# A change to a kernel

A Trainium2 kernel in raw Bass. Each change is traced through the code before it is run; then its result is given, and at the end why.

## The inputs

From the reference program:

~~~python
D_MODEL = 1024
BATCH = 1
SEQ = 256
DEPTH = 2
N_MIXERS = 2
N_MLSTM = (DEPTH + 1) // 2
N_HGRN = DEPTH // 2
CHUNK = 64
M_HEADS = 8
M_DV = D_MODEL // M_HEADS
M_DQK = M_DV // 2
M_QK = M_HEADS * M_DQK
M_V = M_HEADS * M_DV
M_PROJ = 2 * M_QK + 2 * M_V + 2 * M_HEADS
CONV_K = 4
IGATE_CAP = 15.0
HG_EXPAND = 128
HG_HEADS = D_MODEL // HG_EXPAND
HG_DK = HG_EXPAND
HG_DV = D_MODEL // HG_HEADS
HG_PROJ = 2 * HG_HEADS * HG_DK + 2 * D_MODEL
D_FF = 2816
N_EXPERTS = 8
TOP_K = 2
D_FF_EXPERT = D_FF // 2
EPS = 1e-6
NEG = -1e30
F_FLOOR = 1e-30
DEPTH_2 = 1
MEM_LEN = 256
MOBA_HEADS = 8
MOBA_HEAD_DIM = 64
MOBA_BLOCK = 256
MOBA_TOPK = 3
FOX_HEADS = 8
FOX_HEAD_DIM = 64
MEM_HEADS = 4
MEM_HEAD_DIM = 128
Q_BLOCK = 128
ROPE_THETA = 500000.0
ROPE_FRACTION_DIV = 4
N_BRANCHES = 3
D_FF_2 = ((-((-8 * D_MODEL) // 3)) + 255) // 256 * 256
NORM_EPS = 1e-6
MOBA_WIDTH = MOBA_HEADS * MOBA_HEAD_DIM
FOX_WIDTH = FOX_HEADS * FOX_HEAD_DIM
MEM_WIDTH = MEM_HEADS * MEM_HEAD_DIM
def setup_inputs(seed=0):
    out = dict(first_inputs(seed))
    for name, value in second_inputs(seed + 1).items():
        if name != "x":
            out[name + "_2"] = value
    return out
def setup_inputs(seed=0):
    import zlib
    import numpy as np
    out = dict(_drawn_inputs(seed))
    spreads = {}
    factors = {'norm1_w': 3.685,
     'norm2_w': 2.859,
     'm_i_bias': 8.0,
     'm_conv_b': 8.0,
     'm_norm_w': 6.537,
     'h_norm_w': 4.588,
     'g_q_moba_2': 4.199,
     'g_k_moba_2': 5.651,
     'g_q_fox_2': 4.697,
     'g_k_fox_2': 4.615,
     'g_q_mem_2': 8.0,
     'g_k_mem_2': 8.0,
     'g_mem_2': 5.847,
     'b_forget_2': 32.272}
    for name, (base, spread) in spreads.items():
        noise = np.random.default_rng([zlib.crc32(name.encode()), seed]).standard_normal(out[name].shape)
        drawn = base * np.exp(spread * noise) if base else spread * noise
        out[name] = jnp.asarray(drawn.astype(out[name].dtype))
    for name, factor in factors.items():
        out[name] = (out[name] * factor).astype(out[name].dtype)
    return out
~~~

## The kernel

This version passes the check below. Parts that the changes do not touch are left out, as marked.

~~~python
from contextlib import ExitStack
import numpy as np
import concourse.bass as bass
from concourse import mybir
SEQ, D = 256, 1024
KT = D // 128
TT = SEQ // 128
M_HEADS, M_DQK, M_DV = 8, 64, 128
M_QK, M_V = M_HEADS * M_DQK, M_HEADS * M_DV
H_HEADS, H_D = 8, 128
D_FF, N_EXPERTS = 2816, 8
D_GROUP = D_FF // 2
# ... lines 13 to 18 left out
N_RAW, N_HL = 3, 3
N_RAW_E = 6
UNIT = 2048
LEVELS = 7
V_NORM1, V_NORM2, V_C, V_CONVW, V_CONVB, V_MNORM, V_LB, V_HNORM, V_GMIX, V_GMEM, V_GFFN = \
    0, 16, 32, 40, 72, 80, 88, 96, 104, 112, 120
C_ID, C_CAUSAL, C_CAUSALT, C_COS, C_SIN, C_FOX, C_RANK, C_LEVEL = 0, 128, 256, 384, 400, 416, 434, 448
# ... lines 26 to 32 left out
PAIR_HEADS = 2 + 2 + 1 + 2 + 2 + 1 + 2 + 1
PAIR_FFN = PAIR_HEADS + 2 + 1 + 2 + 2
PAIR_LEVELS = PAIR_FFN + 16 + 2 + 2
PAIR_MOE = PAIR_LEVELS + 2 + 2 + 1 + 2 + 1 + 2
E_PAIRS = 16
HALF_PAIRS = 16
# ... lines 39 to 63 left out
FEATURE_TPS = (2, 4, 6, 8, 10, 12, 20, 22)
QK_TPS = FEATURE_TPS[-2] - 7
FEATURE_PAIRS = (2, PAIR_HEADS + 1, PAIR_FFN - 1, PAIR_LEVELS - 1,
# ... lines 67 to 72 left out
assert M_STREAM.count("a") == 12 and M_STREAM.count("w") == 14
def m_bank_s(h):
    return 2 * (h % 2)
def m_bank_o(h):
    return 4 + h % 2
def t_bank_s(gh):
# ... lines 79 to 85 stand in the diff
          (17, 1): ((1, "c"), (1, "g"))}
H_STEPS = tuple(step for at in sorted(H_PLAN) for step in H_PLAN[at])
H_ADA = (2, 3, 4, 5, 9, 10, 13, 15)
# ... lines 89 to 91 left out
assert len(H_ADA) == len(FFN_ADA) == 8
def h_unit_bank(j):
    return 2 * ((PAIR_LEVELS + j % 2) % 4)
def h_step_bank(n):
    return 2 * ((PAIR_LEVELS + 2 + n % 2) % 4)
def shape_constants():
# ... lines 98 to 103 left out
    half = rot // 2
# ... lines 105 to 122 left out
def build(nc, t, out):
    fp, fr, bf, i32 = mybir.dt.float32, mybir.dt.float32r, mybir.dt.bfloat16, mybir.dt.int32
    ALU, ACT, AX = mybir.AluOpType, mybir.ActivationFunctionType, mybir.AxisListType
    ctx = ExitStack()
    with ctx:
# ... lines 128 to 130 left out
        def sem(name):
            return ctx.enter_context(nc.semaphore(name))
        raw = sb("raw", [128, N_RAW, UNIT])
        whi = sb("whi", [128, N_HL, UNIT], fr)
        wlo = sb("wlo", [128, N_HL, UNIT], fr)
        X = sb("X", [128, TT, D])
        AHL = sb("AHL", [128, KT, 2, SEQ], fr)
        AH, AL = AHL[:, :, 0, :], AHL[:, :, 1, :]
# ... lines 139 to 141 left out
        GB = sb("GB", [128, 2, D])
# ... lines 143 to 146 left out
        vec = sb("vec", [128, 128])
        adab = sb("adab", [128, 96])
        mod = sb("mod", [128, 4, KT])
# ... lines 150 to 154 left out
        with ExitStack() as plain:
            AF = plain.enter_context(nc.sbuf_tensor("AF", [128, KT, SEQ], fp))
            TS = plain.enter_context(nc.sbuf_tensor("TS", [128, TT, D], fp))
# ... lines 158 to 163 left out
        ps = ctx.enter_context(nc.psum_tensor("ps", [128, 8, 512], fp))
# ... lines 165 to 177 left out
        scl = col[:, 224:232]
# ... lines 179 to 187 left out
        w_hi, w_lo = sem("w_hi"), sem("w_lo")
        w_used = sem("w_used")
        ada_used = sem("ada_used")
        ada_sum, gate_in, late_gate = sem("ada_sum"), sem("gate_in"), sem("late_gate")
        ps_free = sem("ps_free")
# ... lines 193 to 199 left out
        cleared, ones_set, consts_set = sem("cleared"), sem("ones_set"), sem("consts_set")
        rows_t, vec_set, cond_set = sem("rows_t"), sem("vec_set"), sem("cond_set")
        x_ready, x_part, tile_used, f_high = sem("x_ready"), sem("x_part"), sem("tile_used"), sem("f_high")
        sq_done = sem("sq_done")
        ts_ready, tp_done, a_ready = sem("ts_ready"), sem("tp_done"), sem("a_ready")
# ... lines 205 to 209 left out
        m_sc, m_exp, m_pt, m_o, heads_done = (sem("m_sc"), sem("m_exp"), sem("m_pt"), sem("m_o"), sem("heads_done"))
        h_act, h_vec, f_set, u_free = sem("h_act"), sem("h_vec"), sem("f_set"), sem("u_free")
        l_kq, l_mm, l_free = sem("l_kq"), sem("l_mm"), [sem("l_free0"), sem("l_free1")]
# ... lines 213 to 218 stand in the diff
        tokens_set, crowd_set = sem("tokens_set"), sem("crowd_set")
        pick_set, place_tp, place_set = sem("pick_set"), sem("place_tp"), sem("place_set")
        e_gather, e_high, e_in = sem("e_gather"), sem("e_high"), sem("e_in")
# ... lines 222 to 246 left out
        def h_decay(j, c):
# ... lines 248 to 250 left out
            base = 2048 - (4096 >> j)
# ... lines 252 to 290 left out
        class Walk:
# ... lines 292 to 309 left out
            def next_unit(self):
                u, h = self.unit, self.hl
                self.unit, self.hl = u + 1, (h + 1) % N_HL
                return u, h
            def next_pair(self):
                p, b = self.pair, self.pb
                self.pair, self.pb = p + 1, (b + 1) % 4
                return p, 2 * b
            def after_groups(self, n, pairs=8, hidden=0):
                w = Walk()
                w.slot, w.hl, w.pb, w.ada, w.depth = self.slot, self.hl, self.pb, self.ada, self.depth
                w.uses = [c + n * (18 // self.depth) for c in self.uses]
                w.unit, w.pair = self.unit + n * 18, self.pair + n * pairs
                w.hidden = self.hidden + n * hidden
                w.free_at = {(w.slot + k) % w.depth: (w_lo, w.unit - w.depth + k + 1) for k in range(w.depth)}
                return w
# ... lines 326 to 330 left out
        LEAD = 2
# ... lines 332 to 336 left out
        def _(sp):
# ... lines 338 to 366 left out
            def group(w, wg, wu, wd, side=lambda j: None):
                for c, (c0, n) in enumerate(COLS):
                    t_unit(w, wg, c0, n)
                    side(2 * c)
                    t_unit(w, wu, c0, n)
                    side(2 * c + 1)
                for c in range(2):
                    for n, (k0, nk) in enumerate(KS):
                        m_unit(w, wd, k0, nk, 512 * c)
                        side(12 + 3 * c + n)
# ... lines 377 to 384 left out
            def half(w, names, e, side=lambda j: None):
# ... lines 386 to 454 left out
            with sp.Fori(0, 2) as e:
                half(w.after_groups(e), ("w_gate_2", "w_up_2", "w_down_2"), e)
# ... lines 457 to 463 left out
        @block.gpsimd
        def _(pool):
# ... lines 466 to 472 stand in the diff
        @block.scalar
        def _(act):
            steps = [0]
            def link(ins):
                steps[0] += 1
                ins.then_inc(act_step, 1)
                act.wait_ge(act_step, steps[0])
# ... lines 480 to 494 left out
            def hi(w, n=UNIT):
# ... lines 496 to 499 left out
                act.activation(whi[:, h, 0:n], w.at[s][:, 0:n], ACT.Copy).then_inc(w_hi, 1)
# ... lines 501 to 507 left out
            def root(n, c0=0):
# ... lines 509 to 511 left out
            halves_set = [0]
            def second_half(scale, shift=None, split=True):
                n = halves_set[0]
                halves_set[0] += 1
                act.wait_ge(tp_done, FEATURE_TPS[n])
                bank = 2 * (FEATURE_PAIRS[n] % 4)
                for k in range(4):
                    src = ps[:, bank + k // 2, SEQ * (k % 2):SEQ * (k % 2) + SEQ]
                    if shift is None:
                        ins = act.activation(AF[:, 4 + k, :], src, ACT.Identity, scale=scale[:, 4 + k:5 + k])
                    else:
                        ins = act.activation(AF[:, 4 + k, :], src, ACT.Identity, bias=shift[:, 4 + k:5 + k],
                                             scale=scale[:, 4 + k:5 + k])
                if split:
# ... lines 526 to 531 stand in the diff
                for q in qs:
                    act.wait_ge(tp_done, FEATURE_TPS[n] - 1 + q)
                    bank = 2 * ((FEATURE_PAIRS[n] - 1 + q) % 4)
                    for k in range(4):
                        kk = 4 * q + k
                        act.activation(AH[:, kk, :], ps[:, bank + k // 2, SEQ * (k % 2):SEQ * (k % 2) + SEQ], ACT.Identity,
                                       scale=scale if isinstance(scale, float) else scale[:, kk:kk + 1]).then_inc(f_high, 1)
# ... lines 539 to 543 left out
            def first_squares(n):
                act.activation(idle_col, idle_col, ACT.Sqrt)
                act.wait_ge(x_part, 3 * n + 1)
# ... lines 547 to 549 left out
            def second_squares(n):
                for i in range(TT):
                    act.wait_ge(x_part, 3 * n + 2 + i)
# ... lines 553 to 555 left out
            def group(w, side=lambda j: None, begin=0):
                first_unit, first_pb, done = w.unit - begin, w.pb, w.hidden
                def silu(c):
                    act.wait_ge(w_used, first_unit + 2 * c + 2)
                    at_least(act, hid_done, done + c - 1)
                    n, bank = 2 * COLS[c][1], 2 * ((first_pb + c) % 4)
                    act.activation(sil[:, c % 2, 0:n], ps[:, bank, 0:n], ACT.Silu).then_inc(silu_done, 1)
                for j in range(begin, 18):
                    hi(w, JOBS[j])
                    side(j)
                    if 3 <= j <= 13 and j % 2:
                        silu((j - 3) // 2)
                w.hidden = done + 6
                for _ in range(8):
                    w.next_pair()
            def group_halves(w, n_done):
                first_unit, first_pair, done = w.unit - LEAD, w.pb, 6 * n_done + 12
                def low_half(out, c, up):
                    f = COLS[c][1] // 128
                    bank = 2 * ((first_pair + 2 * c + up) % 4)
                    act.wait_ge(w_used, first_unit + 2 * c + 1 + up)
# ... lines 577 to 603 left out
            def memory_high(bank, q):
                for k in range(4):
                    kk = 4 * q + k
                    ins = act.activation(AH[:, kk, :], ps[:, bank + k // 2, SEQ * (k % 2):SEQ * (k % 2) + SEQ], ACT.Identity,
                                         scale=vec[:, V_GMEM + kk:V_GMEM + kk + 1])
# ... lines 609 to 618 left out
            def expert(v, e, tiles, last=False):
                first = v.unit - LEAD
                banks = [2 * ((v.pb + i) % 4) for i in range(E_PAIRS)]
# ... lines 622 to 660 left out
            def two_experts(v, e, last=False):
                first = v.unit - LEAD
                banks = [2 * ((v.pb + i) % 4) for i in range(E_PAIRS_2)]
# ... lines 664 to 731 left out
            for k in (6, 7):
                ins = act.activation(AF[:, k, :], ps[:, 2 * FEATURE_PAIRS[0] + 1, SEQ * (k - 6):SEQ * (k - 5)], ACT.Identity,
                                     bias=mod[:, 0, k:k + 1], scale=scl[:, k:k + 1])
# ... lines 735 to 745 left out
            act.activation(rows[:, 3, :], rows[:, 3, :], ACT.Ln, bias=1.0).then_inc(g_act, 1)
            take(M_BEFORE[6:7])
            act.wait_ge(g_vec, 2)
            act.activation(rows[:, 7, :], rows[:, 7, :], ACT.Exp, scale=-1.0).then_inc(g_act, 1)
# ... lines 750 to 754 left out
            def values_out(c):
                act.wait_ge(w_used, 6 + 2 * c)
# ... lines 757 to 762 left out
                act.sem_inc(ps_free, 1)
# ... lines 764 to 766 left out
            def output_gate(c):
                act.wait_ge(w_used, 10 + 2 * c)
                act.activation(og[:, :, 512 * c:512 * c + 512], ps[:, 6:8, :], ACT.Tanh, scale=0.5).then_inc(ogs_set, 1)
                act.wait_ge(ogs_set, c + 1)
                act.sem_inc(ps_free, 1)
# ... lines 772 to 781 left out
            for slot in range(M_HEADS + 1):
                if slot in (3, 7):
                    output_gate(slot // 4)
                if slot < M_HEADS:
# ... lines 786 to 790 left out
                    act.activation(em[:, h % 2, 256:384], ps[:, bank, 256:384], ACT.Exp, bias=gcol[:, 1, h:h + 1],
                                   scale=-1.0).then_inc(m_exp, 1)
# ... lines 793 to 811 left out
            for j in range(LEAD):
                hi(w)
# ... lines 814 to 820 stand in the diff
            late += [(wsm[:, :, c0:c0 + 8], w_in2[:, :, F_LOGIT:F_LOGIT + 8]) for c0 in (48, 80)]
            late += [(bias8[r0:r0 + 8, 3:4], t["b_forget_2"].rearrange("o h -> h o")) for r0 in (0, 32)]
            late += [(gains[:, A_D * j:A_D * (j + 1)], t[name].to_broadcast([128, A_D]))
                     for j, name in enumerate(("g_q_moba_2", "g_k_moba_2", "g_q_fox_2", "g_k_fox_2"))]
            late += [(gains[:, 4 * A_D + C_D * j:4 * A_D + C_D * (j + 1)], t[name].to_broadcast([128, C_D]))
                     for j, name in enumerate(("g_q_mem_2", "g_k_mem_2"))]
# ... lines 827 to 830 left out
            group(w, late_parameter, LEAD)
            w.next_pair(), w.next_pair()
# ... lines 833 to 835 left out
            group(w, skip_ada, LEAD)
            w.shallow()
            act.wait_ge(h_vec, 1)
            act.activation(lbc[:, 0:8], lbc[:, 0:8], ACT.Exp).then_inc(h_act, 1)
            hi(w)
# ... lines 841 to 847 stand in the diff
                hi(w)
                if u in H_ADA:
                    skip_raw(w, 1)
            def h_unit_pair(j):
                act.wait_ge(w_used, h_first + 2 * j + 2)
                bank = h_unit_bank(j)
                return ps[:, bank:bank + 2, :]
            def forget_out(c):
                src = h_unit_pair(2 * c)
                cut = slice(1024 * c, 1024 * c + 1024)
                if c == 0:
                    act.wait_ge(l_mm, H_STEPS.index((0, "c")) + 1)
                act.activation(flatA[:, cut].rearrange("p (b n) -> p b n", b=2), src, ACT.Sigmoid)
                act.activation(hk[:, cut].rearrange("p (b n) -> p b n", b=2), src, ACT.Sigmoid, scale=-1.0).then_inc(u_free, 1)
                act.wait_ge(u_free, 2 * c + 1)
                act.wait_ge(h_vec, 2)
                for k in range(4 * c, 4 * c + 4):
                    one = slice(SEQ * k, SEQ * k + SEQ)
                    ins = act.activation(flatA[:, one], flatA[:, one], ACT.Identity, bias=lbc[:, k:k + 1],
                                         scale=lbc[:, 8 + k:9 + k])
# ... lines 868 to 881 left out
            def level_out(c, s):
                n, masked = H_STEPS.index((c, s)), H_STEPS.index((c, 4))
                act.wait_ge(l_mm, n + 1)
# ... lines 885 to 905 left out
            def normed_high(c):
                n = H_STEPS.index((c, "t"))
                act.wait_ge(l_mm, n + 1)
                bank = h_step_bank(n)
                for k in range(4):
                    kk = 4 * c + k
                    act.activation(HH[:, kk, :], ps[:, bank + k // 2, SEQ * (k % 2):SEQ * (k % 2) + SEQ], ACT.Identity,
                                   scale=vec[:, V_HNORM + kk:V_HNORM + kk + 1]).then_inc(n_high, 1)
# ... lines 914 to 1011 left out
            def block_out(j):
                act.wait_ge(w_used, first_unit + 2 * j + 2)
                bank = 2 * ((PAIR_QKV + (0, 2, 3, 5, 7, 9, 11)[j]) % 4)
                link(act.activation(qkv[:, QKV_ORDER[j]], ps[:, bank:bank + 2, :], ACT.Copy))
                act.sem_inc(ps_free, 1)
            def transposed_out(n):
                b, which = NORMED[n][3:5]
                act.wait_ge(tp_done, QK_TPS + n)
# ... lines 1020 to 1023 left out
                act.sem_inc(ps_free, 1)
# ... lines 1025 to 1029 left out
            def fox_rows():
                act.wait_ge(fcum_set, 1)
                for h in range(A_HEADS):
                    ins = act.activation(fox_l[:, h, :], fcum, ACT.Identity, bias=cst[:, C_FOX + 10 + h:C_FOX + 11 + h],
                                         scale=cst[:, C_FOX + 2 + h:C_FOX + 3 + h])
                ins.then_inc(fox_set, 1)
            for j in range(7):
                hi(w)
                if j == 1:
                    act.wait_ge(g_vec, 4)
                    link(act.activation(frow[:, 2, :], frow[:, 1, :], ACT.Exp, scale=-1.0))
                    act.activation(frow[:, 2, :], frow[:, 2, :], ACT.Ln, bias=1.0).then_inc(g_act, 1)
# ... lines 1042 to 1052 left out
            def exponential(gh):
# ... lines 1054 to 1058 left out
                for k, (c0, n) in enumerate(((0, n0), (n0, 256))):
                    ins = act.activation(prb[:, gh % 2, c0:c0 + n], ps[:, bank, c0:c0 + n], ACT.Exp,
                                         bias=nmx[:, 2 * (gh % 2) + k:2 * (gh % 2) + k + 1], scale=dh ** -0.5,
                                         accum_out=rsum[:, 2 * (gh % 2) + k:2 * (gh % 2) + k + 1])
                ins.then_inc(t_exp, 1)
            def gate(u):
                _, b, c, _ = ATT_UNITS[u]
                act.wait_ge(w_used, first_unit + u + 1)
# ... lines 1067 to 1069 left out
                act.sem_inc(ps_free, 1)
# ... lines 1071 to 1078 left out
            his(w, len(ATT_UNITS) - ATT_INSIDE)
            features_high(0.5)
            his(w, 3)
# ... lines 1082 to 1088 stand in the diff
            group_halves(w, 1)
        @block.tensor
        def _(pe):
            w = Walk()
            stage = [0]
            def pair(w):
                p, bank = w.next_pair()
                at_least(pe, ps_free, p - 3)
                return bank
            def three(o, sh, sl, mh, ml, first, last):
# ... lines 1099 to 1102 left out
            def input_half(q):
                if halves_in[0] < 2 * inputs[0] and q == halves_in[0] % 2:
                    halves_in[0] += 1
                    pe.wait_ge(a_ready, halves_in[0])
            def t_unit(w, bank, n=256, between=lambda: None):
                u, h = w.next_unit()
                pe.wait_ge(w_lo, u + 1)
                wh = whi[:, h, 0:KT * n].rearrange("p (k n) -> p k n", k=KT)
                wl = wlo[:, h, 0:KT * n].rearrange("p (k n) -> p k n", k=KT)
                for f in range(n // 128):
                    for k in range(KT):
                        if k % 4 == 0:
                            input_half(k // 4)
                        ins = three(ps[:, bank, SEQ * f:SEQ * (f + 1)], wh[:, k, 128 * f:128 * (f + 1)],
                                    wl[:, k, 128 * f:128 * (f + 1)], AH[:, k, :], AL[:, k, :], k == 0, k == KT - 1)
# ... lines 1118 to 1123 stand in the diff
                wh = whi[:, h, 0:KT * n].rearrange("p (k n) -> p k n", k=KT)
                wl = wlo[:, h, 0:KT * n].rearrange("p (k n) -> p k n", k=KT)
                for f in range(n // 128):
                    cut = slice(128 * f, 128 * (f + 1))
                    for k in range(KT):
                        ins = pe.matmul(ps[:, bank + f, :], wh[:, k, cut], AHL[:, k, :, :].rearrange("p a t -> p (a t)"),
                                        start=k == 0, stop=False)
                        ins = pe.matmul(ps[:, bank + f, 0:SEQ], wl[:, k, cut], AH[:, k, :], start=False, stop=k == KT - 1)
                ins.then_inc(w_used, 1)
            def m_unit(w, bank, k0, nk, kts, sh=AH, sl=AL, s0=0, n=512, tiles=TT, t0=0, between=lambda: None,
# ... lines 1134 to 1137 left out
                pe.wait_ge(w_lo, u + 1)
                wh = whi[:, h, 0:nk * n].rearrange("p (k n) -> p k n", k=nk)
                wl = wlo[:, h, 0:nk * n].rearrange("p (k n) -> p k n", k=nk)
# ... lines 1141 to 1150 left out
                ins.then_inc(w_used, 1)
# ... lines 1152 to 1156 left out
            def keep_busy(w, n, bank=None):
                if bank is None:
                    at_least(pe, ps_free, w.pair - 3)
                    bank = 2 * w.pb
                for _ in range(n):
                    pe.matmul(ps[:, bank, 0:SEQ], ident, ones[:, :], start=True, stop=True)
            def transposes(w, before=0):
                stage[0] += 1
                keep_busy(w, before)
                for q in range(2):
                    pe.wait_ge(ts_ready, 2 * stage[0] - 1 + q)
# ... lines 1168 to 1172 left out
                    ins.then_inc(tp_done, 1)
            def new_input(whole=False):
                inputs[0] += 1
                if whole:
                    halves_in[0] = 2 * inputs[0]
                    pe.wait_ge(a_ready, halves_in[0])
# ... lines 1179 to 1182 left out
                return ins
            def ada_rows(bank, sums, n0):
                for c in range(2):
# ... lines 1186 to 1194 stand in the diff
                        continue
                    bank = pair(w)
                    t_unit(w, bank, n)
                    t_unit(w, bank + 1, n)
                between()
                for c in range(2):
                    bank = pair(w)
                    for k0, nk in KS:
                        if c == 0:
                            pe.wait_ge(hid_done, done + min(6, (k0 + nk + 1) // 2))
                        m_unit(w, bank, k0, nk, FT, HH, HL, by_tile=c == 1 and k0 == KS[-1][0])
                if halves:
                    for _ in range(HALF_PAIRS - 14):
                        w.next_pair()
                w.hidden = done + 6
# ... lines 1210 to 1219 left out
            def memory_transposes(q, bank):
                pe.wait_ge(ts_ready, 2 * stage[0] + 1 + q)
# ... lines 1222 to 1441 left out
            def m_gate_half(n):
                c, k0, i = n // 4, 4 * (n // 2 % 2), n % 2
                if i == 0:
# ... lines 1445 to 1449 left out
                    pe.wait_ge(w_lo, u + 1)
                else:
                    u, h_ = w.unit - 1, (w.hl - 1) % N_HL
                wh = whi[:, h_, :].rearrange("p (k n) -> p k n", k=4)
                wl = wlo[:, h_, :].rearrange("p (k n) -> p k n", k=4)
# ... lines 1455 to 1458 left out
                if i:
                    ins.then_inc(w_used, 1)
# ... lines 1461 to 1483 left out
            def normed_half(q):
# ... lines 1485 to 1489 left out
                ins.then_inc(tp_done, 1)
# ... lines 1491 to 1496 left out
            assert first_bank == spare_bank
# ... lines 1498 to 1500 left out
            pe.wait_ge(ts_ready, 2 * stage[0])
            normed_half(1)
            pe.wait_ge(ada_used, 20)
            ada_cols(sum_bank, 0, acc[:, 1, :], 1024, 8)
            ada_cols(sum_bank, 8, acc[:, 2, :], 0, 8).then_inc(ada_sum, 1)
# ... lines 1506 to 1523 stand in the diff
            def level_product(c, s):
                n = H_STEPS.index((c, s))
# ... lines 1526 to 1544 left out
                ins.then_inc(l_mm, 1)
            def value_product(c):
# ... lines 1547 to 1558 left out
                ins.then_inc(l_mm, 1)
            def normed_transposes(c):
# ... lines 1561 to 1568 left out
                ins.then_inc(l_mm, 1)
            def gate_sums(c):
# ... lines 1571 to 1574 left out
                ada_rows(h_step_bank(n), sums, n0).then_inc(l_mm, 1)
            def column_sums(c):
# ... lines 1577 to 1580 left out
                ada_cols(h_step_bank(n), 0, sums, n0, 8).then_inc(l_mm, 1)
            def h_steps(u, end):
                for c, s in H_PLAN.get((u, end), ()):
                    if s == "g":
                        gate_sums(c)
                    elif s == "c":
                        column_sums(c)
                    elif s == "o":
                        value_product(c)
                    elif s == "t":
# ... lines 1591 to 1593 left out
            for u in range(16):
                j = u // 2
# ... lines 1596 to 1607 stand in the diff
                pe.wait_ge(h_ready, 1 + k0 // 4)
                for c in range(2):
                    if k0 == 0:
# ... lines 1611 to 1616 left out
            keep_busy(w, 4)
# ... lines 1618 to 1779 left out
            def stream_half(u, i):
                kind, b, c, k0 = ATT_UNITS[u]
                if i == 0:
# ... lines 1783 to 1788 left out
                    pe.wait_ge(w_lo, n + 1)
                wh = whi[:, unit_at[u], :].rearrange("p (k n) -> p k n", k=4)
                wl = wlo[:, unit_at[u], :].rearrange("p (k n) -> p k n", k=4)
# ... lines 1792 to 1796 left out
                if i == 1:
                    ins.then_inc(w_used, 1)
# ... lines 1799 to 1822 left out
            for q in range(2):
# ... lines 1824 to 1828 left out
                ins.then_inc(tp_done, 1)
            keep_busy(w, 3)
            new_input()
# ... lines 1832 to 1842 stand in the diff
            def link_count(n):
                dve.sem_inc(vec_step, n)
            def link(ins):
                steps[0] = steps[0] + 1
                ins.then_inc(vec_step, 1)
                dve.wait_ge(vec_step, steps[0])
# ... lines 1849 to 1855 left out
            def bank_of(w):
                return 2 * w.pb
            def lo(w, n=UNIT):
# ... lines 1859 to 1861 left out
                dve.tensor_tensor(wlo[:, h, 0:n], w.at[s][:, 0:n], whi[:, h, 0:n].bitcast(fp), ALU.subtract)\
                   .then_inc(w_lo, 1)
# ... lines 1864 to 1888 left out
            def root(n, width, c0=0, first=None, whole=True):
                root_begin(n, width, c0, first)
                root_end(n, c0, whole)
            def root_begin(n, width, c0, first=None):
# ... lines 1893 to 1895 left out
                else:
                    link(dve.scalar_tensor_tensor(m, ss[:, 2:4], 1.0 / width, first, ALU.mult, ALU.add))
                dve.reciprocal(y, m).then_inc(root_in, 1)
                counts["root"] += 1
            def root_end(n, c0, whole=True):
                m, y, s = ms[:, c0:c0 + n], rs[:, c0:c0 + n], nt[:, c0:c0 + n]
                dve.wait_ge(root_out, counts["root"])
                link(dve.tensor_tensor(s, y, y, ALU.mult))
                link(dve.tensor_tensor(s, s, m, ALU.mult))
# ... lines 1905 to 1911 stand in the diff
                if by_parts:
                    first = nt[:, 2:4]
                    link(dve.tensor_scalar(first, ss[:, 0:2], 1.0 / D, EPS, ALU.mult, ALU.add))
                    counts["sq"] += 2
                    dve.wait_ge(sq_done, counts["sq"])
                    root(2, D, first=first, whole=whole)
                else:
                    root(2, D, whole=whole)
# ... lines 1920 to 1927 left out
            def features_low(w, scale, qs=(0, 1), frees=(1, 1)):
                for q in qs:
                    counts["tp"] += 1
                    bank = bank_of(w)
                    for k in range(4):
                        kk = 4 * q + k
                        dve.wait_ge(f_high, counts["high"] + 2 * (k // 2) + 2)
                        ins = dve.scalar_tensor_tensor(AL[:, kk, :], ps[:, bank + k // 2, SEQ * (k % 2):SEQ * (k % 2) + SEQ],
                                                       scale if isinstance(scale, float) else scale[:, kk:kk + 1],
                                                       AH[:, kk, :].bitcast(fp), ALU.mult, ALU.subtract)
                    counts["high"] += 4
                    ins.then_inc(a_ready, 1)
                    counts["a"] += 1
                    dve.wait_ge(a_ready, counts["a"])
                    w.next_pair()
                    if frees[q]:
                        dve.sem_inc(ps_free, frees[q])
                if qs[-1]:
                    assert w.pair == FEATURE_PAIRS[counts["half"]] + 1
                    counts["half"] += 1
            def to_features(w, scale, shift=None, split=True):
                for q in range(2):
                    counts["tp"] += 1
                    if q:
                        counts["half"] += 1
                        counts["set"] += 1
                        dve.wait_ge(half_set, counts["set"])
                        assert w.pair == FEATURE_PAIRS[counts["half"] - 1]
                        w.next_pair()
                        dve.sem_inc(ps_free, 1)
                        if split:
                            dve.tensor_tensor(AL[:, 4:8, :], AF[:, 4:8, :], AH[:, 4:8, :].bitcast(fp), ALU.subtract)\
                               .then_inc(a_ready, 1)
                            counts["a"] += 1
                        continue
                    dve.wait_ge(tp_done, counts["tp"])
                    bank = bank_of(w)
                    for k in range(4):
                        kk = 4 * q + k
                        src = ps[:, bank + k // 2, SEQ * (k % 2):SEQ * (k % 2) + SEQ]
                        if shift is None:
                            ins = dve.tensor_scalar(AF[:, kk, :], src, scale[:, kk:kk + 1], None, ALU.mult)
                        else:
                            ins = dve.tensor_scalar(AF[:, kk, :], src, scale[:, kk:kk + 1], shift[:, kk:kk + 1],
                                                    ALU.mult, ALU.add)
                    free(w, ins)
                    if not split:
                        continue
                    half_ = slice(4 * q, 4 * q + 4)
                    link(dve.tensor_copy(AH[:, half_, :], AF[:, half_, :]))
                    dve.tensor_tensor(AL[:, half_, :], AF[:, half_, :], AH[:, half_, :].bitcast(fp), ALU.subtract)\
                       .then_inc(a_ready, 1)
                    counts["a"] += 1
# ... lines 1981 to 1986 stand in the diff
            def residual(w, c, used, gate=None, tile=None, s=None):
                bank = bank_of(w)
                cut = slice(512 * c, 512 * c + 512)
                tmp = tok(flatA[:, 1024 * c:1024 * c + 1024])
                if tile is None:
                    dve.wait_ge(w_used, used)
                    if gate is None:
                        free(w, dve.tensor_tensor(X[:, :, cut], X[:, :, cut], ps[:, bank:bank + 2, :], ALU.add))
                        if s is not None:
                            dve.sem_inc(s, 1)
# ... lines 1997 to 2006 left out
                for i in range(TT):
                    if i == 0:
                        dve.wait_ge(tile_used, tile)
                    else:
                        dve.wait_ge(w_used, used)
# ... lines 2012 to 2019 left out
                dve.sem_inc(ps_free, 1)
# ... lines 2021 to 2031 left out
            def evac_t(w, c, done):
# ... lines 2033 to 2039 left out
                dve.tensor_tensor(hl, hid[:, c % 2, 0:n], hh.bitcast(fp), ALU.subtract).then_inc(hid_done, 1)
# ... lines 2041 to 2045 left out
            def gate_sum(w, c, done):
# ... lines 2047 to 2050 left out
                dve.sem_inc(ps_free, 1)
# ... lines 2052 to 2234 left out
            def norm_begin(c):
                counts["sq"] += 1
                dve.wait_ge(sq_done, counts["sq"])
# ... lines 2238 to 2260 left out
            dve.sem_inc(heads_done, 1)
# ... lines 2262 to 2280 left out
            first_out = w.unit - 4
            lo(w)
            ffn_ada(0, 0)
# ... lines 2284 to 2291 stand in the diff
            def first_columns():
                dve.wait_ge(ada_sum, 5)
                columns(w, 0, 1, 0)
                norm_scale(mod[:, 1, :], vec[:, V_NORM1 + 8:V_NORM1 + 16])
            def second_gate():
                dve.wait_ge(ada_sum, 4)
# ... lines 2298 to 2305 stand in the diff
            link(dve.tensor_tensor(lbc[:, 0:8], lbc[:, 0:8], lbc[:, 0:8], ALU.subtract))
            both(dve.tensor_scalar(lbc[:, 8:16], lbc[:, 0:8], -1.0, 1.0, ALU.mult, ALU.add), h_vec, 2)
# ... lines 2308 to 2313 left out
            def level_update(c, s):
                before = H_STEPS.index((c, s - 1))
                dve.wait_ge(l_mm, before + 1)
# ... lines 2317 to 2336 left out
            def level_mask(c, s):
# ... lines 2338 to 2341 left out
                dve.wait_ge(l_mm, n + 1)
# ... lines 2343 to 2350 left out
            def heads_out(c):
                n = H_STEPS.index((c, "o"))
                dve.wait_ge(l_mm, n + 1)
# ... lines 2354 to 2356 left out
                dve.sem_inc(l_free[n % 2], 1)
            def heads_norm(c):
                counts["sq"] += 1
                dve.wait_ge(sq_done, counts["sq"])
                root(8, M_DV, 8 * c)
                for i in range(TT):
                    half = TS[:, i, 512 * c:512 * c + 512].rearrange("p (h n) -> p h n", h=4)
# ... lines 2364 to 2565 left out
            def expert_low(v, n, tiles, last=False):
                for q in range(2):
                    dve.wait_ge(e_high, n + q + 1)
                    low, high = (a[:, 4 * q:4 * q + 4, 0:128 * tiles] for a in (AL, AH))
# ... lines 2570 to 2651 left out
            def two_experts(v, e, last=False):
# ... lines 2653 to 2686 left out
                def next_low(q):
# ... lines 2688 to 2693 left out
                    low, high = (a[:, 4 * q:4 * q + 4, :] for a in (AL, AH))
# ... lines 2695 to 2754 left out
            base, before = steps[0], dict(counts)
# ... lines 2756 to 2821 left out
            def norm_block(n):
# ... lines 2823 to 2827 left out
                sq = GB[:, 0, :].rearrange("p (g d) -> p g d", d=dh)
# ... lines 2829 to 2888 left out
            def split_values(gh):
# ... lines 2890 to 2894 left out
                dve.tensor_tensor(hl, ps[:, bank, 0:SEQ], hh.bitcast(fp), ALU.subtract).then_inc(t_y, 1)
            def merge(u):
                _, b, c, _ = ATT_UNITS[u]
                dve.wait_ge(g_tanh, 2 * b + c + 1)
                dve.wait_ge(w_used, first_unit + u + 1)
# ... lines 2900 to 2938 left out
            counts["ts"] += 2
            dve.sem_inc(ts_ready, 2)
            features_low(w, 0.5)
            first_unit = w.unit - LEAD
            for c in range(2):
# ... lines 2944 to 2950 stand in the diff
           "ffn_w_gate", "ffn_w_up", "ffn_w_down", "moe_router", "moe_w_gate", "moe_w_up", "moe_w_down", "mem_2",
           "g_mix_2", "w_in_2", "b_forget_2", "g_q_moba_2", "g_k_moba_2", "g_q_fox_2", "g_k_fox_2", "g_q_mem_2",
# ... lines 2953 to 2966 left out
~~~

## The check

Each version is built for the chip and then run in the instruction-level simulator with its race detector on. The run must end, and the outputs must be finite and agree with the reference within bounds. A version can fail by a data race, a semaphore race, a deadlock, NaN or inf, wrong values, a read of memory that it has not written, or a refusal by the build. The simulator fills memory that was never written with NaN and refuses most reads of bytes that still belong to an earlier tile.

## Change 1, to the kernel above

~~~diff
--- before.py
+++ after.py
@@ -79,7 +79,7 @@
     return 2 * (gh % 2)
 def t_bank_o(n):
     return 4 + n % 2
-H_PLAN = {(0, 1): ((0, "g"), (0, "c")), (4, 1): ((0, 0),), (5, 0): ((0, 1),), (5, 1): ((0, 2),), (6, 0): ((0, 3),), (6, 1): ((0, 4),),
+H_PLAN = {(1, 1): ((0, "g"), (0, "c")), (4, 1): ((0, 0),), (5, 0): ((0, 1),), (5, 1): ((0, 2),), (6, 0): ((0, 3),), (6, 1): ((0, 4),),
           (7, 0): ((0, 5),), (7, 1): ((0, 6),), (8, 0): ((0, 7),), (8, 1): ((1, 0),), (9, 0): ((0, 8), (1, 1)),
           (9, 1): ((1, 2),), (10, 0): ((1, 3), (0, "o")), (10, 1): ((1, 4),), (11, 0): ((1, 5),), (11, 1): ((1, 6),),
           (12, 0): ((1, 7),), (12, 1): ((1, 8),), (13, 1): ((1, "o"),), (14, 1): ((0, "t"),), (16, 1): ((1, "t"),),
@@ -213,6 +213,7 @@
         n_ts, n_high, h_ready = sem("n_ts"), sem("n_high"), sem("h_ready")
         mem_in, sum_clear, fox_w_set = sem("mem_in"), sem("sum_clear"), sem("fox_w_set")
         half_set, hn_half, mod_set = sem("half_set"), sem("hn_half"), sem("mod_set")
+        dve_first, act_first = sem("dve_first"), sem("act_first")
         head_out = sem("head_out")
         tile_low, kv_in = sem("tile_low"), sem("kv_in")
         at_clear = sem("at_clear")
@@ -466,7 +467,7 @@
             pool.memset(ones[:, :], 1.0).then_inc(ones_set, 1)
             pool.wait_ge(columns_in, 16)
             pool.tensor_copy(wsm[:, :, 32:40], wsm[:, :, 8:16]).then_inc(columns_set, 1)
-            pool.wait_ge(x_part, 6)
+            pool.wait_ge(l_mm, 2)
             pool.memset(at, 0.0).then_inc(at_clear, 1)
             pool.wait_ge(l_mm, len(H_STEPS))
             pool.memset(Y, 0.0).then_inc(sum_clear, 1)
@@ -526,6 +527,24 @@
                     link(ins)
                     ins = act.activation(AH[:, 4:8, :], AF[:, 4:8, :], ACT.Copy)
                 ins.then_inc(half_set, 1)
+            def high_parts(scale, shift=None):
+                n = halves_set[0]
+                halves_set[0] += 1
+                for q in range(2):
+                    act.wait_ge(tp_done, FEATURE_TPS[n] - 1 + q)
+                    bank = 2 * ((FEATURE_PAIRS[n] - 1 + q) % 4) + 1
+                    for k in (4 * q + 2, 4 * q + 3):
+                        act.activation(AH[:, k, :], ps[:, bank, SEQ * (k % 2):SEQ * (k % 2) + SEQ], ACT.Identity,
+                                       bias=0.0 if shift is None else shift[:, k:k + 1], scale=scale[:, k:k + 1])\
+                           .then_inc(act_first, 1)
+                if shift is None:
+                    return
+                for q in range(2):
+                    bank = 2 * ((FEATURE_PAIRS[n] - 1 + q) % 4) + 1
+                    for k in (4 * q + 2, 4 * q + 3):
+                        ins = act.activation(AF[:, k, :], ps[:, bank, SEQ * (k % 2):SEQ * (k % 2) + SEQ], ACT.Identity,
+                                             bias=shift[:, k:k + 1], scale=scale[:, k:k + 1])
+                    ins.then_inc(half_set, 1)
             def features_high(scale, qs=(0, 1)):
                 n = halves_set[0]
                 halves_set[0] += qs[-1]
@@ -814,7 +833,7 @@
                 skip_first(j)
             first_squares(0)
             second_squares(0)
-            second_half(scl, mod[:, 2, :])
+            high_parts(scl, mod[:, 2, :])
             act.dma_start(GB[:, 0, :], t["ada_b"][1:2, 2 * D:3 * D].to_broadcast([128, D])).then_inc(gate_in, 16)
             w.pair, w.pb = PAIR_FFN, PAIR_FFN % 4
             late = [(wsm[:, :, 40:48], wview(t["moe_router"][0]))]
@@ -841,7 +860,7 @@
             first_squares(1)
             hi(w)
             second_squares(1)
-            second_half(scl, mod[:, 0, :])
+            high_parts(scl, mod[:, 0, :])
             act.dma_start(GB[:, 1, :], t["ada_b"][1:2, 5 * D:6 * D].to_broadcast([128, D])).then_inc(late_gate, 16)
             h_first = w.unit - LEAD
             def h_hi(u):
@@ -1082,7 +1101,7 @@
             first_squares(3)
             hi(w)
             second_squares(3)
-            features_high(vec[:, V_GFFN:V_GFFN + 8])
+            high_parts(vec[:, V_GFFN:V_GFFN + 8])
             w.pair, w.pb = PAIR_FFN2, PAIR_FFN2 % 4
             group_halves(w, 0)
             his(w, LEAD)
@@ -1118,6 +1137,35 @@
                     if f == 0:
                         between()
                 ins.then_inc(w_used, 1)
+            early = [0]
+            def high_first(w, banks, apart=False):
+                base = early[0]
+                early[0] += 4
+                opened = []
+                for x, bank in enumerate(banks):
+                    u, h = w.next_unit()
+                    pe.wait_ge(w_lo, u + 1)
+                    wh = whi[:, h, :].rearrange("p (k n) -> p k n", k=KT)
+                    wl = wlo[:, h, :].rearrange("p (k n) -> p k n", k=KT)
+                    opened.append((bank, wh))
+                    for f in range(2):
+                        cut = slice(128 * f, 128 * (f + 1))
+                        o = ps[:, bank + f, 0:SEQ] if apart else ps[:, bank, SEQ * f:SEQ * (f + 1)]
+                        for n, k in enumerate((0, 2, 1, 3, 4, 6, 5, 7)):
+                            if x == 0 and f == 0:
+                                pe.wait_ge(act_first if k % 4 > 1 else dve_first, base + 2 * (k // 4) + k % 2 + 1)
+                            pe.matmul(o, wh[:, k, cut], AH[:, k, :], start=n == 0 and (apart or f == 0), stop=False,
+                                      skip_group_check=True)
+                            pe.matmul(o, wl[:, k, cut], AH[:, k, :], start=False, stop=False, skip_group_check=True)
+                for bank, wh in opened:
+                    for q in range(2):
+                        input_half(q)
+                        for f in range(2):
+                            o = ps[:, bank + f, SEQ:2 * SEQ] if apart else ps[:, bank, SEQ * f:SEQ * (f + 1)]
+                            for k in range(4 * q, 4 * q + 4):
+                                ins = pe.matmul(o, wh[:, k, 128 * f:128 * (f + 1)], AL[:, k, :], start=False, stop=k == KT - 1,
+                                                skip_group_check=True)
+                    ins.then_inc(w_used, 1)
             def t_unit_halves(w, bank, n):
                 u, h = w.next_unit()
                 pe.wait_ge(w_lo, u + 1)
@@ -1186,9 +1234,15 @@
                     ins = pe.matmul(ps[:, bank + c, :], ones[:, 0:128], sums[:, n0 + 512 * c:n0 + 512 * (c + 1)],
                                     start=True, stop=True)
                 return ins
-            def group(w, between=lambda: None, halves=False):
+            def group(w, between=lambda: None, halves=False, begin=False):
                 done = w.hidden
                 for c, (_, n) in enumerate(COLS):
+                    if begin and c == 0:
+                        bank = pair(w)
+                        high_first(w, (bank,) if halves else (bank, bank + 1), halves)
+                        if halves:
+                            t_unit_halves(w, pair(w), n)
+                        continue
                     if halves:
                         t_unit_halves(w, pair(w), n)
                         t_unit_halves(w, pair(w), n)
@@ -1506,18 +1560,16 @@
             m_unit(w, first_bank, 4, 4, KT)
             m_unit(w, second_bank, 4, 4, KT, by_tile=True)
             transposes(w, 11)
-            keep_busy(w, 4)
             new_input()
             assert w.pair == PAIR_FFN
             def second_gate():
                 pe.wait_ge(ada_used, 29)
                 ada_rows(pair(w), acc[:, 2, :], 1024).then_inc(ada_sum, 1)
-            group(w, second_gate)
+            group(w, second_gate, begin=True)
             pe.wait_ge(ada_used, 32)
             ada_cols(pair(w), 0, acc[:, 0, :], 0, 16).then_inc(ada_sum, 1)
             group(w)
             transposes(w, 10)
-            keep_busy(w, 4)
             new_input()
             assert w.pair == PAIR_LEVELS
             group_of = [a.rearrange("p (g t) -> p g t", g=16) for a in (hk, hq)]
@@ -1596,12 +1648,14 @@
                 if u % 2 == 0:
                     pe.wait_ge(ps_free, PAIR_LEVELS - 3 + min(j, 1))
                     at_least(pe, u_free, j - 1)
-                if u < 8:
+                if u == 0:
+                    high_first(w, (h_unit_bank(0), h_unit_bank(0) + 1))
+                elif u == 1:
+                    pe.wait_ge(ps_free, PAIR_LEVELS)
+                elif u < 8:
                     t_unit(w, h_unit_bank(j) + u % 2, between=lambda: h_steps(u, 0))
                 else:
                     m_unit(w, h_unit_bank(j), 4 * (u % 2), 4, KT, between=lambda: h_steps(u, 0))
-                if u == 0:
-                    pe.wait_ge(ps_free, PAIR_LEVELS)
                 h_steps(u, 1)
             out_banks = pair(w), pair(w)
             for k0 in (0, 4):
@@ -1832,11 +1886,10 @@
             m_matrix(w, 2, by_tile=True)
             stage[0] = 8
             transposes(w, 10)
-            keep_busy(w, 8)
-            new_input(whole=True)
+            new_input()
             assert w.pair == PAIR_FFN2 and w.pb == PAIR_FFN2 % 4
             with pe.Fori(0, 2) as e:
-                group(w.after_groups(e, HALF_PAIRS, 6), halves=True)
+                group(w.after_groups(e, HALF_PAIRS, 6), halves=True, begin=True)
         @block.vector
         def _(dve):
             steps = [0]
@@ -1905,7 +1958,7 @@
                 link(dve.tensor_scalar(s, s, -0.5, 1.5, ALU.mult, ALU.add))
                 if whole:
                     link(dve.tensor_tensor(y, y, s, ALU.mult))
-            counts = dict(half=0, set=0, high=0, root=0, sq=0, ts=0, tp=0, a=0)
+            counts = dict(half=0, set=0, high=0, first=0, root=0, sq=0, ts=0, tp=0, a=0)
             def row_scales(by_parts, whole=True):
                 counts["sq"] += 2
                 dve.wait_ge(sq_done, counts["sq"])
@@ -1981,6 +2034,53 @@
                 if not split:
                     dve.sem_inc(a_ready, 2)
                     counts["a"] += 2
+                dve.wait_ge(a_ready, counts["a"])
+            def first_parts(w, scale, shift=None):
+                assert w.pair == FEATURE_PAIRS[counts["half"]] - 1
+                counts["half"] += 1
+                for q in range(2):
+                    counts["tp"] += 1
+                    dve.wait_ge(tp_done, counts["tp"])
+                    bank = 2 * ((w.pb + q) % 4)
+                    for k in (4 * q, 4 * q + 1):
+                        src = ps[:, bank, SEQ * (k % 2):SEQ * (k % 2) + SEQ]
+                        if shift is None:
+                            ins = dve.tensor_scalar(AH[:, k, :], src, scale[:, k:k + 1], None, ALU.mult)
+                        else:
+                            ins = dve.tensor_scalar(AH[:, k, :], src, scale[:, k:k + 1], shift[:, k:k + 1], ALU.mult, ALU.add)
+                        ins.then_inc(dve_first, 1)
+                counts["first"] += 4
+            def low_parts(w, scale):
+                dve.wait_ge(dve_first, counts["first"])
+                for q in range(2):
+                    bank = bank_of(w)
+                    for k in range(4 * q, 4 * q + 4):
+                        if k % 4 == 2:
+                            dve.wait_ge(act_first, counts["first"] - 2 + 2 * q)
+                        ins = dve.scalar_tensor_tensor(AL[:, k, :], ps[:, bank + k % 4 // 2, SEQ * (k % 2):SEQ * (k % 2) + SEQ],
+                                                       scale[:, k:k + 1], AH[:, k, :].bitcast(fp), ALU.mult, ALU.subtract)
+                    ins.then_inc(a_ready, 1)
+                    counts["a"] += 1
+                    dve.wait_ge(a_ready, counts["a"])
+                    w.next_pair()
+                    dve.sem_inc(ps_free, 1)
+            def shifted_low_parts(w, scale, shift):
+                for q in range(2):
+                    bank = 2 * ((w.pb + q) % 4)
+                    for k in (4 * q, 4 * q + 1):
+                        ins = dve.tensor_scalar(AF[:, k, :], ps[:, bank, SEQ * (k % 2):SEQ * (k % 2) + SEQ],
+                                                scale[:, k:k + 1], shift[:, k:k + 1], ALU.mult, ALU.add)
+                link(ins)
+                dve.wait_ge(dve_first, counts["first"])
+                for q in range(2):
+                    counts["set"] += 1
+                    dve.wait_ge(half_set, counts["set"])
+                    w.next_pair()
+                    dve.sem_inc(ps_free, 1)
+                    half_ = slice(4 * q, 4 * q + 4)
+                    dve.tensor_tensor(AL[:, half_, :], AF[:, half_, :], AH[:, half_, :].bitcast(fp), ALU.subtract)\
+                       .then_inc(a_ready, 1)
+                    counts["a"] += 1
                 dve.wait_ge(a_ready, counts["a"])
             def norm_scale(scale_cols, norm_cols):
                 link(dve.scalar_tensor_tensor(scl, scale_cols, 1.0, norm_cols, ALU.add, ALU.mult))
@@ -2284,8 +2384,9 @@
             out_matrix(w, first_out, 1)
             norm_scale(mod[:, 3, :], vec[:, V_NORM2:V_NORM2 + 8])
             normalise(X, True)
-            to_features(w, scl, mod[:, 2, :])
+            first_parts(w, scl, mod[:, 2, :])
             lo(w)
+            shifted_low_parts(w, scl, mod[:, 2, :])
             ffn_ada(0, 1)
             dve.tensor_tensor(lbc[:, 0:8], vec[:, V_LB:V_LB + 8], vec[:, V_LB:V_LB + 8], ALU.subtract)\
                .then_inc(h_vec, 1)
@@ -2298,8 +2399,9 @@
                 free(w, gate_rows(1, bank_of(w)))
             w = groups(w, GB[:, 1, :], 3, x_part, side=ffn_ada, between=first_columns, hidden_out=second_gate)
             normalise(X, True)
-            to_features(w, scl, mod[:, 0, :])
+            first_parts(w, scl, mod[:, 0, :])
             lo(w)
+            shifted_low_parts(w, scl, mod[:, 0, :])
             dve.wait_ge(h_act, 1)
             link(dve.reciprocal(lbc[:, 8:16], lbc[:, 0:8]))
             link(dve.tensor_tensor(lbc[:, 0:8], lbc[:, 0:8], lbc[:, 8:16], ALU.mult))
@@ -2944,7 +3046,8 @@
                 los(w, 2)
                 residual(w, c, first_unit + 2 * c + 2, tile=5 if c else None, s=x_part)
             normalise(X, True)
-            features_low(w, vec[:, V_GFFN:V_GFFN + 8])
+            first_parts(w, vec[:, V_GFFN:V_GFFN + 8])
+            low_parts(w, vec[:, V_GFFN:V_GFFN + 8])
             groups(w, None, 7, out_ready, last=True)
 _INPUTS = ["x", "c", "ada_w", "ada_b", "norm1_w", "norm2_w", "final_norm_w", "m_w_in", "m_i_bias", "m_f_bias",
            "m_conv_w", "m_conv_b", "m_norm_w", "m_w_out", "h_w_in", "h_lb_logits", "h_norm_w", "h_w_out",
~~~

### Trace

1. The diff, hunk by hunk.
 - H_PLAN: the steps (0,"g"),(0,"c") move from (0,1) to (1,1).
 - Semaphores `dve_first` and `act_first` are added.
 - Pool: the memset of `at` waits for `l_mm` 2 instead of `x_part` 6.
 - ACT: `high_parts` replaces `second_half` twice and the last `features_high`. It touches AH/AF k = 2,3,6,7 and the odd bank of each feature pair.
 - PE: `high_first` is added, with `group(begin=True)`, the u = 0/1 rework, `keep_busy` removals and `new_input()` without `whole`.
 - DVE: `first_parts`, `low_parts` and `shifted_low_parts` are added, along with `counts["first"]`.

2. H_PLAN. `H_STEPS` is built over sorted keys. (1,1) still sorts before (4,1), so g and c keep indices 0 and 1 and every `H_STEPS.index` keeps its value. At u = 0 `h_steps(0,1)` is now empty. At u = 1 the loop waits for `ps_free` PAIR_LEVELS, then runs g and c. The between-slots (0,0) and (1,0), which are no longer called, have no entries in the table.

3. Could step g write a bank still being read? `h_step_bank(0)` is 2*((PAIR_LEVELS+2)%4), the banks of feature pair PAIR_LEVELS-2. The wait for `ps_free` PAIR_LEVELS still precedes it, now at u = 1. The unit banks belong to PAIR_LEVELS-4, covered by the u = 0 wait for PAIR_LEVELS-3. Step c takes the banks of PAIR_LEVELS-1, covered by the same wait for PAIR_LEVELS.

4. Pool. Can `l_mm` 2 form a cycle? It needs u = 0 and the g and c products. The first level product that could need `at` is (0,0) at (4,1), later on PE. `forget_out(0)` already waits for `l_mm` 2. The new point is later than the old: `h_first` work starts only after `x_part` 6 led to the transposes. The aliasing of `at` is left out, as are the readers of `at_clear`, so no finding rests there.

5. `high_parts` indices. With n = `halves_set[0]`, it waits for `FEATURE_TPS[n]-1+q`, which for the last input is 21 then 22. The banks are those of pairs FEATURE_PAIRS[n]-1 and FEATURE_PAIRS[n], plus 1. `first_parts` asserts `w.pair == FEATURE_PAIRS[half]-1` and reads bank 2*((pb+q)%4), the even one. At q = 0, ACT reads the odd bank at columns 0:256 (k=2) and 256:512 (k=3), while DVE reads the even bank for k=0,1. The engines never share a bank in these first passes.

6. Could the second passes collide? `shifted_low_parts` re-reads only even banks; ACT's second pass re-reads only odd banks. `low_parts` does read the odd bank: `bank + k % 4 // 2` is bank+1 for k%4 = 2,3. Before it stands `act_first >= counts["first"]-2+2*q`. At the third use counts is 12, giving 10 at q=0 and 12 at q=1. ACT has then raised base 8 by 2 and by 4, exactly its reads of that odd bank. With shift None ACT returns and never comes back to it.

7. Freeing the banks. `shifted_low_parts` does `link(ins)` after all four even-bank reads, then waits for `half_set` once per q before `sem_inc(ps_free, 1)`. `half_set` rides the later of two ACT reads; ACT is strict FIFO in the Trainium skill's account of ScalarE queues. `half_set` used to rise once per input and now rises twice, and `counts["set"]` rises twice too. `low_parts` frees after its `a_ready` wait.

8. Visibility of AH and AF on DVE. AF k = 0,1,4,5 come from DVE and are closed by `link`. AH k = 0,1,4,5 are closed by `dve.wait_ge(dve_first, counts["first"])`. ACT's AF and AH precede its `half_set` increment. The vector engine page warns that DRAIN does not protect a same-engine read-after-write; both cases here carry a semaphore wait. The second input of the AL subtract is therefore complete in every slice.

9. AH being overwritten too early? Both writers wait for `tp_done` of this input. PE raises it after the earlier matmuls that read AH and AL, which complete in program order. AF's previous DVE temporaries precede `ts_ready`, hence also `tp_done`. The later `forget_out` write to flatA waits for `w_used`, which follows `a_ready`.

10. `high_first` waits. For base 0 the order k = 0,2,1,3,4,6,5,7 gives dve 1, act 1, dve 2, act 2, dve 3, act 3, dve 4, act 4. Writers increment in order k=0,1,4,5 on DVE and 2,3,6,7 on ACT. All match. The three calls traced have base 0, 4, 8, and `counts["first"]` ends at 12.

11. Accumulation bits, unsplit form. f=0,n=0 has `start`, which clears the whole 2 KiB bank. The f=1 half starts at columns 256:512 without `start`; its bits are clear, so the first product overwrites and the `wl` product adds. Low products then add to both halves. No further `start` hits that bank, because x=1 uses bank+1.

12. Split form. Each f has its own bank and its own `start`, filling 0:256. The low products go to 256:512 without `start`: the bits are clear, k=0 overwrites and later k add. That equals the layout of `t_unit_halves`, where wh*AH+wl*AH is on the left and wh*AL on the right.

13. Units and counts. `ins.then_inc(w_used, 1)` stands in the loop over `opened`, so two units give two increments. Both units are held in a ring of N_HL = 3. Does PE wait for a second unit that DVE makes too late? In the FFN, DVE runs `lo(w)`, later `first_parts`, then `lo(w)`, before `shifted_low_parts`; ACT has done both `hi` before. In H, ACT does `hi(w)` before and after `first_squares(1)`, ahead of `high_parts`. DVE likewise has its `lo(w)` before the low parts. PE's wait for unit 1 thus needs nothing from PE that comes after it.

14. The loop `pe.Fori(0, 2)`. `early[0]` is 8 in the single traced body, so the waits are 9..12 in both trips and are already met in the second. AH is not rewritten there. `input_half` now waits inside the body on fixed `a_ready` values; the first trip waits truly and the second passes. The `whole` removal relies on `halves_in` being level beforehand. The preceding `new_input()` input is consumed by the output matrix; that helper's body is partly left out.

15. Pairs and shapes. With `begin`, c=0 takes one pair unsplit, or two split, as before. COLS[0] has 256 columns, since D_GROUP 1408 is five times 256 plus 128, so KT*256 = 2048 fits `whi[:, h, :]`. Removed `keep_busy` calls write a scratch bank only; `pair(w)`, or in H the u = 0 wait for PAIR_LEVELS-3, carries the same `ps_free` wait.

16. New operands. `tensor_scalar` into an fp32r AH has the same role as the `tensor_copy` before it, and PSUM supplies one tensor input. `scalar_tensor_tensor` takes one PSUM and one SBUF input. `bias=0.0` is an immediate, like `bias=1.0` with Ln. The GB DMAs follow ACT's `tp_done` waits, which sit behind `sq_done`, `ts_ready` and the transposes.

17. Weighing. No printed line leads to a failure. The riskiest new access is DVE's read of ACT's odd bank in `low_parts`, closed by `dve.wait_ge(act_first, counts["first"] - 2 + 2 * q)`. Next is the unstarted f=1 half, closed by the bank-wide clear of the f=0 start. What remains is the unseen aliasing of `at` and the unseen total of semaphores. The forecast is a pass.

Verdict before the run: it passes the check (chance of passing: 86 in 100).

### Result

The version failed with a data race.

~~~text
PsumBankConflict: PSUM bank conflict (core 0): DVE READ(ps) and the earlier PE WRITE(ps) both use PSUM bank 0, partitions 0-31, and nothing orders them: the earlier instruction is PE instruction #6495 and engine DVE is only synchronized with PE instructions through #6485.
Prior Instruction I-10049 :  PE Matmult out=[dt.float32@ps_set:[[4096, 128], [1, 256]]] in=[dt.float32@ones_set:[[256, 128], [1, 256]], dt.float32@cst_set:[[1472, 128], [1, 128]]] start_tensor_calc=True stop_tensor_calc=True tile_size=(128, 128) tile_position=(0, 0) 
Current Instruction I-13317 : DVE TensorScalarPtr wait:S[tp_done]>=15 out=[dt.float32r@AHL_set:[[4096, 128], [1, 256]]] in=[dt.float32@ps_set:[[4096, 128], [1, 256]], dt.float32@vec_set+120:[[128, 128], [1, 1]]] op0=AluOpType.mult reverse0=False op1=AluOpType.bypass reverse1=False apply_transpose=False is_tensor_scalar_addr=False is_scalar_tensor_tensor=False is_tensor_tensor_scan=False negate_second_output=False  update:S[dve_first]++1
~~~

## Trying a fix

DVE reads `ps` bank 0 after `tp_done>=15` and is synchronized with PE only through #6485; PE #6495 is a `ones`-by-`ident` matmul of `keep_busy`, which `transposes(w, 10)` runs first. The operand `vec+120` is `V_GFFN`, so this is the third `first_parts`. It waits for `counts["tp"]`. `features_low` advances that count by one per half, so 12 becomes 14, and the next is 15. `FEATURE_TPS` needs 21 and 22: likely six query and key transposes at 13 to 18 also raise `tp_done`. The replaced `features_low` waited for `f_high`, not for this count. A repair can supply the true totals. `FEATURE_TPS` indexed by `counts["half"] - 1`, as in `high_parts`, does so for both halves and all three calls.

~~~diff
--- before.py
+++ after.py
@@ -2041,5 +2041,5 @@
                 for q in range(2):
                     counts["tp"] += 1
-                    dve.wait_ge(tp_done, counts["tp"])
+                    dve.wait_ge(tp_done, FEATURE_TPS[counts["half"] - 1] - 1 + q)
                     bank = 2 * ((w.pb + q) % 4)
                     for k in (4 * q, 4 * q + 1):
~~~

The third call now waits for 21 and 22. PE raises these only after the `keep_busy` matmuls and the transposes of that half, so the bank conflict and the early write of AH both close. The build's assertion on `w.pair` fixes the index, and the first two calls should keep 5, 6 and 7, 8. The wait adds no increment and no cycle, since PE's transposes do not need `dve_first`. The main remaining risk is the unprinted `m_unit` lines, on which the level of `halves_in` rests. Chance of passing: 88 in 100.

The patched version passed the check.

The run confirms that waiting for 21 and 22 removes the conflict; it did not test separately what fills 13 to 18, which the try guessed at left-out lines, and the patched version was not run on a chip. The patch cures the fault. It gives up no part of the change, only reads made before the transposes had filled the banks. In the printed lines no other new wait uses `counts["tp"]`.

## Why change 1 failed

A wait for at least a count orders a reader after a write only if the count cannot be reached before that write. Before the change ACT's wait stood between PE and DVE's low parts. The Trainium skill's PSUM page says TensorE writing and VectorE reading one bank and quadrant at once raises `PSUM_COLLISION`, mostly with wrong data read. A chip would be harmed (not run).

The trace in hindsight. The forecast before the first run was wrong. Step 9 failed: "Both writers wait for `tp_done` of this input". That holds for ACT, whose 21 and 22 step 5 worked out, but DVE's `dve.wait_ge(tp_done, counts["tp"])` was never given a number at the third use.

The kernel before the change was safe although its `features_low` advanced the same lagging count. It never waited on it: `dve.wait_ge(f_high, ...)` followed ACT, which had waited for `FEATURE_TPS[n] - 1 + q`. Replacing that call removed this chain, and no step listed it as removed.

Step 15 looked only at the deleted `keep_busy` calls and passed over the ones inside `transposes(w, 10)`. Its phrase "write a scratch bank only" is loose, since no bank is set aside for them: without a `bank` argument `keep_busy` takes `bank = 2 * w.pb`, the bank of the next pair, which inside `transposes` is the bank that DVE reads next. Step 5's claim that the engines never share a bank compared ACT with DVE only and left PE out. Step 17's "No printed line leads to a failure" is false: the printed `FEATURE_TPS` and the printed wait on `counts["tp"]` are lines that lead to this one.

To carry over. When a helper that waited through another engine is replaced by one that waits on a producer's semaphore with a local counter, compute that counter at every call against the producer's total, above all after a stretch where the producer increments and the counter does not.
